# A change to a kernel

A Trainium2 kernel in Tile for eight cores. Each change is traced through the code before it is run; then its result is given, and at the end why.

## The inputs

From the reference program:

~~~python
D_MODEL = 1024
BATCH = 1
SEQ = 256
DEPTH = 2
CHUNK = 64
HEAD_DIM = 64
SWA_HEADS = 8
SWA_KV_HEADS = 2
SWA_WINDOW = 128
WINDOW_CHUNKS = SWA_WINDOW // CHUNK
NUM_BUCKETS = 32
MAX_DISTANCE = 128
GLA_HEADS = 4
GLA_DK = 64
GLA_DV = 128
GLA_GATE_RANK = 16
GLA_GATE_TAU = 16.0
CONV_CH = 512
CONV_K = 3
BRANCH_WIDTH = 512
N_BRANCH = 3
MEM_LEN = 256
X_HEADS = 4
X_HEAD_DIM = D_MODEL // X_HEADS
DENSE_FF = 2816
N_EXPERTS = 8
TOP_K = 2
EXPERT_FF = 3584
MOE_BLOCK = 128
N_DENSE = (DEPTH + 1) // 2
N_MOE = DEPTH // 2
LN_EPS = 1e-5
DEEPNORM_ALPHA = (2 * DEPTH) ** 0.25
DEEPNORM_BETA = (8 * DEPTH) ** -0.25
IN_SPLITS = [SWA_HEADS * HEAD_DIM, SWA_KV_HEADS * HEAD_DIM, SWA_KV_HEADS * HEAD_DIM,
             GLA_HEADS * GLA_DK, GLA_HEADS * GLA_DK, GLA_HEADS * GLA_DV, GLA_HEADS * GLA_DV, GLA_GATE_RANK,
             CONV_CH, CONV_CH, CONV_CH,
             N_BRANCH * D_MODEL]
D_IN = sum(IN_SPLITS)
kernel_name = 'hybrid_gated_swa_gla_conv_moe_deepnorm'
~~~

The reference program's inputs, by name, type and shape, before any split over the cores:

~~~text
x: bfloat16 [1, 256, 1024]
mem: bfloat16 [1, 256, 1024]
w_in: bfloat16 [2, 1024, 6928]
b_merge: bfloat16 [2, 3, 1024]
attn_sink: bfloat16 [2, 8]
rel_bias: bfloat16 [32, 8]
w_alpha2: bfloat16 [2, 16, 256]
b_alpha2: bfloat16 [2, 256]
gla_gain: bfloat16 [2, 512]
conv_w: bfloat16 [2, 3, 512]
w_branch: bfloat16 [2, 3, 512, 1024]
w_out: bfloat16 [2, 1024, 1024]
ln1_g: bfloat16 [2, 1024]
ln1_b: bfloat16 [2, 1024]
w_xq: bfloat16 [2, 1024, 1024]
w_xkv: bfloat16 [2, 1024, 2048]
w_xo: bfloat16 [2, 1024, 1024]
ln2_g: bfloat16 [2, 1024]
ln2_b: bfloat16 [2, 1024]
w_ff_gu: bfloat16 [1, 1024, 5632]
w_ff_d: bfloat16 [1, 2816, 1024]
w_router: bfloat16 [1, 1024, 8]
b_router: bfloat16 [1, 8]
w_e_gu: bfloat16 [1, 8, 1024, 7168]
w_e_d: bfloat16 [1, 8, 3584, 1024]
ln3_g: bfloat16 [2, 1024]
ln3_b: bfloat16 [2, 1024]
~~~

## The kernel

This version passes the check below. Parts that the changes do not touch are left out, as marked.

~~~python
import numpy as np
import ml_dtypes
import concourse.bass as bass
from concourse import mybir
BF = mybir.dt.bfloat16
F32 = mybir.dt.float32
F32R = mybir.dt.float32r
AF = mybir.ActivationFunctionType
OP = mybir.AluOpType
AX = mybir.AxisListType
MESH = ("core_a", "core_b", "hbm")
ALLG = [list(range(8))]
ALPHA = float(4 ** 0.25)
EPS = 1e-5
NB = 88
KO = (0, 2, 4, 6, 1, 3, 5, 7)
PACE = 100
DBG = None
def input_shard_spec():
    return {
        "b_merge": (None, None, MESH),
        "attn_sink": (None, MESH),
        "rel_bias": (None, MESH),
        "w_alpha2": (None, None, ("core_a", "core_b")),
        "b_alpha2": (None, ("core_a", "core_b")),
        "gla_gain": (None, MESH),
        "conv_w": (None, None, MESH),
        "w_branch": (None, None, None, MESH),
        "w_xq": (None, None, ("core_a", "core_b")),
        "w_xo": (None, ("core_a", "core_b"), "hbm"),
        "w_ff_d": (None, MESH, None),
        "w_e_gu": (None, MESH, None, None),
        "w_e_d": (None, MESH, None, None),
    }
def _bucket_onehot():
    rel = np.arange(-127, 64)
    nb, max_exact = 16, 8
    ret = (rel > 0).astype(np.int32) * nb
    n = np.abs(rel)
    large = max_exact + (np.log(np.maximum(n, 1) / max_exact) / np.log(128 / max_exact)
                         * (nb - max_exact)).astype(np.int32)
    large = np.minimum(large, nb - 1)
    b = ret + np.where(n < max_exact, n, large)
    oh = np.zeros((32, 192), np.float32)
    oh[b, np.arange(191)] = 1.0
    return oh
def kernel(tc, ins, outs):
    nc = tc.nc
    V, S, G, T, D = nc.vector, nc.scalar, nc.gpsimd, nc.tensor, nc.sync
    out = outs[0]
    dbg = DBG
    def mm(o, l, r, start, stop, pos=None):
        T.matmul(o, lhsT=l, rhs=r, start=start, stop=stop, tile_position=pos)
    def act(o, i, f, bias=0.0, scale=1.0, acc=None):
        S.activation(o, i, f, bias=bias, scale=scale, accum_out=acc)
    def stt(o, a, s, b, op0, op1, acc=None):
        V.scalar_tensor_tensor(o, a, s, b, op0, op1, accum_out=acc)
# ... lines 58 to 64 left out
    c_iota = np.tile(np.arange(1, 129, dtype=np.float32)[None], (128, 1))
# ... lines 66 to 75 left out
    c_f32 = np.concatenate([c_bones, c_lt, c_rep, c_ident, c_all], 1)
    d_bf = nc.inline_tensor(c_bf, name="cbf")
    d_f32 = nc.inline_tensor(c_f32, name="cf32")
    d_oh = nc.inline_tensor(_bucket_onehot().astype(ml_dtypes.bfloat16), name="coh")
    d_line = nc.dram_tensor("biasline", [64 * 192 + 64], BF)
    pid = D.partition_id()
    with tc.sbuf_pool(name="R1", bufs=1) as R1, \
            tc.sbuf_pool(name="R2", bufs=1) as R2, \
            tc.sbuf_pool(name="R3", bufs=1) as R3, \
            tc.sbuf_pool(name="sb", bufs=1) as sb, \
            tc.psum_pool(name="ps", bufs=8) as pp, \
            tc.manual_schedule(engines={mybir.EngineType.PE, mybir.EngineType.SP}):
        def ps(dtype=F32):
            return pp.tile([128, 512 if dtype == F32 else 1024], dtype, name="bank", tag="bank")
        def st(shape, dtype, name, tag=None, bufs=1):
            return sb.tile(shape, dtype, name=name, tag=tag or name, bufs=bufs)
        cnts = {}
        tbo = {}
        tbn = [5 * 16384]
        def tb(shape, dtype, key, at=None):
            n = int(np.prod(shape[1:])) * (2 if dtype == BF else 4)
            n = (n + 31) // 32 * 32
            if key not in tbo:
                if at is not None:
                    tbo[key] = tbo[at]
                else:
                    tbo[key] = tbn[0]
                    tbn[0] += n
                    assert tbn[0] <= 7 * 16384, (key, tbn[0])
            cnts[key] = cnts.get(key, -1) + 1
            return R1.tile(shape, dtype, name=f"{key}_{cnts[key]}", offset=tbo[key])
        d3o = {}
        d3n = [45056]
        def d3(shape, dtype, key, at=None):
            n = int(np.prod(shape[1:])) * (2 if dtype == BF else 4)
            if key not in d3o and at is not None:
                d3o[key] = d3o[at]
            if key not in d3o:
                d3o[key] = d3n[0]
                d3n[0] += n
                assert d3n[0] <= 56832, (key, d3n[0])
            cnts[key] = cnts.get(key, -1) + 1
            return R2.tile(shape, dtype, name=f"{key}_{cnts[key]}", offset=d3o[key])
        S.preload_act_table_set("natural_log_exp_and_others")
        for key, n in (("rc", 4096), ("rab", 4096), ("wbr", 2048), ("wbc", 2048), ("wfd2", 2048)):
            tbo[key] = tbn[0]
            tbn[0] += n
        cbf = st([128, 1088], BF, "cbf")
        cf = st([128, 520], F32, "cf")
        S.dma_start(out=cbf[:, 0:128], in_=d_bf[:, 0:128])
        ident, Umat, U128, Hm, Om, ones64 = (cbf[:, 0:128], cbf[:, 128:256], cbf[:, 256:384], cbf[:, 384:512],
                                             cbf[:, 512:640], cbf[:, 640:704])
        bones, ltm, rep, identf, allm = (cf[:, 0:128], cf[:, 128:256], cf[:, 256:384],
                                                 cf[:, 384:512], cf[:, 512:520])
        iota1 = cbf[:, 704:704 + NB]
        Esel = [cbf[:, 832:960], cbf[:, 960:1088]]
        xtok = R1.tile([128, 2, 1024], BF, name="xtok", offset=0)
        for tt in range(2):
            S.dma_start(out=xtok[:, tt, :], in_=ins["x"][0, tt * 128:(tt + 1) * 128, :])
        S.dma_start(out=cbf[:, 128:1088], in_=d_bf[:, 128:1088])
        xg = st([128, 256], BF, "xg")
        rb = st([32, 1], BF, "rb")
        oh = st([32, 192], BF, "oh")
        with nc.allow_non_contiguous_dma(reason="tiny parameter vectors"):
            S.dma_start(out=rb[:], in_=ins["rel_bias"][:, :])
        S.dma_start(out=oh[:], in_=d_oh[:, :])
        def ldw(o, i):
            D.dma_start(out=o, in_=i)
            D.nop(cycle_cnt=PACE)
        def load_win(l):
            W = R3.tile([128, 8, 1104], BF, name=f"win{l}", offset=0)
            src = ins["w_in"][l]
            def ld(c0, n, off):
                kk = 8 if n == 16 or (l == 0 and n == 64) else 4 if n == 64 or l == 0 else 2
                for k in range(0, 8, kk):
                    D.dma_start(out=W[:, k:k + kk, c0:c0 + n], in_=src[k * 128:(k + kk) * 128, bass.ds(off, n)].rearrange("(k p) c -> p k c", p=128))
# ... lines 152 to 172 left out
        def load_small(name, shape, src, eng=None):
            t = st(shape, BF, name)
            (eng or G).dma_start(out=t[:], in_=src)
            small[name] = t
            return t
        with nc.allow_non_contiguous_dma(reason="tiny parameter vectors"):
            wa = st([32, 2, 64], BF, "wa")
            G.dma_start(out=wa[0:16, :, :], in_=ins["w_alpha2"][:, :, :].rearrange("l r c -> r l c"))
# ... lines 181 to 183 left out
            sk = load_small("sk", [128, 2], ins["attn_sink"][:, :].rearrange("l o -> (o l)").partition_broadcast(128))
        def load_ln(idx, eng):
            t = st([128, 2, 256], BF, f"lnc{idx}", tag="lnc", bufs=2)
            for j, nm in enumerate(("g", "b")):
                src = ins[f"ln{idx % 3 + 1}_{nm}"][idx // 3].rearrange("(g c) -> g c", g=4)
                eng.dma_start(out=t[:, j, :], in_=src.unsqueeze(1).to_broadcast([4, 32, 256]))
            return t
        wr = st([128, 8, 8], BF, "wr")
        brt = st([32, 8], BF, "brt")
        bm = st([128, 2, 3], BF, "bm")
        with nc.allow_non_contiguous_dma(reason="tiny parameter vectors"):
            D.dma_start(out=bm[:], in_=ins["b_merge"][:, :, :].rearrange("l i p -> p l i"))
            D.dma_start(out=wr[:], in_=ins["w_router"][0].rearrange("(k p) e -> p k e", p=128))
# ... lines 197 to 203 left out
        V.memset(epst[:], EPS)
        onet = st([128, 1], F32, "onet")
        V.memset(onet[:], 1.0)
        xr = st([128, 8, 2, 4, 32], BF, "xr0", tag="xr")
        for tt in range(2):
            tp = ps(BF)
            for kt in range(8):
                T.transpose(tp[:, kt * 128:kt * 128 + 128], xtok[:, tt, kt * 128:kt * 128 + 128], ident)
            for g in range(4):
                for h in range(2):
                    src = tp[:, (2 * g + h) * 128:(2 * g + h) * 128 + 128].rearrange("p (r t) -> p r t", t=32)
                    (V.tensor_copy if (g + h) % 2 else S.copy)(xr[:, tt * 4:tt * 4 + 4, h, g, :], src)
        rbb = st([32, 64], BF, "rbb")
        V.tensor_copy(rbb[:], rb[:].to_broadcast([32, 64]))
        bl = ps()
        mm(bl[0:64, 0:192], rbb[:], oh[:], True, True)
        line = tb([64, 192], BF, "line", at="rab")
        V.tensor_copy(line[:], bl[0:64, 0:192])
        dl = d_line[:]
        S.dma_start(out=dl[0:64 * 192].rearrange("(p c) -> p c", p=64), in_=line[:])
        bias = R2.tile([128, 2, 128], BF, name="bias", offset=56832)
        biasb = tb([64, 128], BF, "biasb", at="wbc")
        skew = dl[63:63 + 64 * 191].rearrange("(p c) -> p c", c=191)[:, 0:128]
        S.dma_start(out=biasb[:], in_=skew)
        for h in range(2):
            for c in range(2):
                V.tensor_copy(bias[64 * h:64 * h + 64, c, :], biasb[:])
        V.memset(bias[0:64, 0, 0:64], -1e30)
        def load_wbr(l):
            t = tb([128, 8, 128], BF, "wbr")
            tcw = tb([64, 8, 128], BF, "wbc")
            for i in range(3):
                dst = t[64 * i:64 * i + 64, :, :] if i < 2 else tcw[:]
                for r in range(0, 8, 4):
                    D.dma_start(out=dst[:, r:r + 4, :],
                                in_=ins["w_branch"][l, i, r * 64:r * 64 + 256].rearrange("(r p) c -> p r c", p=64))
            return t, tcw
        def load_wout(l):
            t = R2.tile([128, 8, 1024], BF, name=f"wout{l}", offset=l * 16384)
            for k in range(8):
                for h in range(2):
                    ldw(t[:, k, h * 512:h * 512 + 512], ins["w_out"][l, k * 128:k * 128 + 128, h * 512:h * 512 + 512])
            return t
        GU6 = 3 * 16384
        GU4 = 4 * 16384
        def fold_load(l):
            wk = R1.tile([128, 8, 256], BF, name=f"wk{l}", offset=GU6)
            wv = R1.tile([128, 8, 256], BF, name=f"wv{l}", offset=GU6 + 4096)
            wq = R1.tile([128, 8, 256], BF, name=f"wq{l}", offset=GU6 + 8192)
            wo = R1.tile([128, 2, 512], BF, name=f"wo{l}", offset=GU6 + 12288)
# ... lines 254 to 256 left out
                            in_=ins["w_xkv"][l, k4 * 256:k4 * 256 + 256, bass.ds(p2 * 256, 256)].rearrange("(k p) c -> p k c", p=128))
            for k4 in range(4):
                D.dma_start(out=wq[:, k4 * 2:k4 * 2 + 2, :],
                            in_=ins["w_xq"][l, k4 * 256:k4 * 256 + 256, :].rearrange("(k p) c -> p k c", p=128))
            for k4 in range(4):
                D.dma_start(out=wv[:, k4 * 2:k4 * 2 + 2, :],
                            in_=ins["w_xkv"][l, k4 * 256:k4 * 256 + 256, bass.ds(p2 * 256 + 1024, 256)].rearrange("(k p) c -> p k c", p=128))
            for k in range(2):
                D.dma_start(out=wo[:, k, :], in_=ins["w_xo"][l, k * 128:k * 128 + 128, :])
            return wk, wv, wq, wo
        memT = R1.tile([128, 8, 256], BF, name="memT", offset=GU4)
        def mem_load():
            t = tb([128, 2, 1024], BF, "memt", at="rc")
            for h in range(2):
                D.dma_start(out=t[:, h, :], in_=ins["mem"][0, h * 128:h * 128 + 128, :])
            return t
        def mem_T(memt):
            for h in range(2):
                tp = ps(BF)
                for kt in range(8):
                    T.transpose(tp[:, kt * 128:kt * 128 + 128], memt[:, h, kt * 128:kt * 128 + 128], ident)
                (V.tensor_copy if h else S.copy)(memT[:, :, h * 128:h * 128 + 128], tp[:].rearrange("p (k m) -> p k m", k=8))
        def fold_tiles(l):
            o0 = GU4 + 4096
            kT = R1.tile([128, 2, 256], BF, name=f"kT{l}", offset=o0)
            vT = R1.tile([128, 2, 256], BF, name=f"vT{l}", offset=o0 + 1024)
            wqT = R1.tile([128, 2, 1024], BF, name=f"wqT{l}", offset=o0 + 2048)
            A = R2.tile([128, 8, 256], BF, name=f"A{l}", offset=32768 + l * 6144)
            B = R2.tile([128, 2, 512], BF, name=f"B{l}", offset=32768 + 4096 + l * 6144)
            return kT, vT, wqT, A, B
        def fold_kv(w, dst):
            b = ps()
            for db in range(2):
                for kt in range(8):
                    mm(b[:, db * 256:db * 256 + 256], w[:, kt, db * 128:db * 128 + 128], memT[:, kt, :], kt == 0, kt == 7)
            S.copy(dst[:].rearrange("p d m -> p (d m)"), b[:])
        def fold_qT(wq, wqT):
            for db in range(2):
                tq = ps(BF)
                for kt in range(8):
                    T.transpose(tq[:, kt * 128:kt * 128 + 128], wq[:, kt, db * 128:db * 128 + 128], ident)
                (V.tensor_copy if db else S.copy)(wqT[:, db, :], tq[:])
        def fold_A(A, wqT, kT):
            for hh in range(4):
                a = ps()
                for k in range(2):
                    kt = hh * 2 + k
                    for db in range(2):
                        mm(a[:, k * 256:k * 256 + 256], wqT[:, db, kt * 128:kt * 128 + 128], kT[:, db, :], db == 0, db == 1)
                (V.tensor_copy if hh % 2 else S.copy)(A[:, hh * 2:hh * 2 + 2, :].rearrange("p k m -> p (k m)"), a[:])
        def fold_B(B, vT, wo):
            for mh in range(2):
                a = ps()
                for db in range(2):
                    mm(a[:], vT[:, db, mh * 128:mh * 128 + 128], wo[:, db, :], db == 0, db == 1)
                (V.tensor_copy if mh else S.copy)(B[:, mh, :], a[:])
        def allgather(dst, src):
            with tc.collective(replica_groups=ALLG, shared_outs=[dst], sems=1) as cc:
                inc = cc.remote_dma_broadcast_einops(dst, src, remote_sem=cc.sems[0], repeat="R p f -> S p R f")
                cc.wait_inc(cc.sems[0], inc, acquire=[dst])
        def alltoall(dst, src, pat):
            with tc.collective(replica_groups=ALLG, shared_outs=[dst], sems=1) as cc:
                inc = cc.remote_dma_broadcast_einops(dst, src, remote_sem=cc.sems[0], rearrange=pat)
                cc.wait_inc(cc.sems[0], inc, acquire=[dst])
        def layer_norm(hps, xres, idx, need_f32=True):
            lnc = lncs[idx]
            r = st([128, 256], F32, "lr")
            stats = st([128, 2], F32, "lstats")
            stt(r[:], xres, ALPHA, hps, OP.mult, OP.add, acc=stats[:, 0:1])
            p = ps()
            act(p[:, 256:512], r[:], AF.Square, acc=stats[:, 1:2])
            mm(p[:, 0:2], bones, stats[:], True, True)
            nv = st([128, 1], F32, "lnv")
            V.tensor_scalar(nv[:], p[:, 0:1], p[:, 0:1], p[:, 1:2], OP.mult, OP.subtract)
            lg = st([128, 1], F32, "llg")
            act(lg[:], nv[:], AF.Ln, bias=epst[:], scale=-1.0)
            rs = st([128, 1], F32, "lrs")
            act(rs[:], lg[:], AF.Exp, scale=-0.5)
            t = st([128, 256], F32, "lt")
            stt(t[:], r[:], p[:, 0:1], lnc[:, 0, :], OP.subtract, OP.mult)
            xb = st([128, 256], BF, "xb")
            stt(xb[:], t[:], rs[:], lnc[:, 1, :], OP.mult, OP.add)
            xf = None
            if need_f32:
                xf = st([128, 256], F32, "xf", bufs=2)
                stt(xf[:], t[:], rs[:], lnc[:, 1, :], OP.mult, OP.add)
            if idx + 2 < 6:
                lncs[idx + 2] = load_ln(idx + 2, D)
            return xb, xf
        def transpose2(xb):
            tp = ps(BF)
            for h in range(2):
                T.transpose(tp[:, h * 128:h * 128 + 128], xb[:, h * 128:h * 128 + 128], ident)
            xT = st([128, 256], BF, "xT")
            S.copy(xT[:, 0:128], tp[:, 0:128])
            V.tensor_copy(xT[:, 128:256], tp[:, 128:256])
            return xT
        def sum8_psum(recv):
            p = ps()
            for r in range(8):
                mm(p[:, 0:256], ident, recv[:, r, :], r == 0, r == 7)
            return p
        def mixer(l, xr, W):
            def xk(kt):
                g, h = kt // 2, kt % 2
                return xr[:, :, h, g, :]
            def chm(c0, n):
                p = ps()
                for kt in KO:
                    mm(p[0:n, 0:256], W[:, kt, c0:c0 + n], xk(kt), kt == 0, kt == 7)
                return p
            p3 = chm(384, 80)
            blr = tb([32, 256], BF, "blr")
            V.memset(blr[:], 1.0)
            V.tensor_copy(blr[0:16, :], p3[64:80, 0:256])
            p0 = chm(0, 128)
            q = tb([64, 256], BF, "q")
            kp = tb([64, 320], BF, "kp")
            V.memset(kp[:, 0:64], 0.0)
            V.tensor_copy(q[:], p0[0:64, 0:256])
            S.copy(kp[:, 64:320], p0[64:128, 0:256])
            pz = ps()
            for tt in range(2):
                mm(pz[:, tt * 64:tt * 64 + 64], blr[0:17, tt * 128:tt * 128 + 128], wa[0:17, l, :], True, True)
            az = tb([128, 128], F32, "az")
            mz = tb([128, 128], F32, "mz")
            V.tensor_scalar(mz[:], pz[:, 0:128], 0.0, 2.0, OP.min, OP.mult)
            V.tensor_tensor(az[:], mz[:], pz[:, 0:128], OP.subtract)
            act(az[:], az[:], AF.Exp)
            act(az[:], az[:], AF.Ln, bias=onet[:])
            la = tb([128, 2, 64], BF, "la")
            stt(la[:].rearrange("p a b -> p (a b)"), mz[:], 0.5, az[:], OP.mult, OP.subtract)
            psc = ps()
            for c in range(4):
                par, tt = c % 2, c // 2
                mm(psc[64 * par:64 * par + 64, tt * 128:tt * 128 + 128], q[:, c * 64:c * 64 + 64],
                   kp[:, c * 64:c * 64 + 128], True, True, pos=(0, 64 * par))
            ptok = [ps(), ps()]
            for tt in range(2):
# ... lines 396 to 403 left out
            pgv = pg[:, 0:512].rearrange("p (a b) -> p a b", b=64)
            mm(pgv[:, 0:5:4, :], Umat, la[:], True, True)
            mm(pgv[:, 1:6:4, :], U128, la[:], True, True)
            for blk, ones in ((2, Hm), (3, Om)):
                mm(pgv[:, blk, :], U128, la[:, 0, :], True, False)
                mm(pgv[:, blk, :], ones, la[:, 1, :], False, True)
            eg = tb([128, 6, 64], F32, "eg")
            act(eg[:].rearrange("p a b -> p (a b)"), pg[:, 0:384], AF.Exp)
# ... lines 412 to 493 left out
            rg = tb([64, 256], F32, "rg")
            act(rg[:], pss[0:64, 0:256], AF.Ln, scale=1.0 / 128.0, bias=epst[0:64, :])
            act(rg[:], rg[:], AF.Exp, scale=-0.5)
            V.tensor_tensor(brs[:], brs[:], pog[0:64, 0:256], OP.mult)
            S.copy(yab[0:64, :], po[0:64, 0:256])
            V.tensor_tensor(yab[64:128, :], brs[:], rg[:], OP.mult)
            with tc.collective(replica_groups=ALLG, shared_outs=[rc[:], rab[:]], sems=2) as cc:
                i1 = cc.remote_dma_broadcast_einops(rc[:], yc[:], remote_sem=cc.sems[0], repeat="R p f -> S p R f")
                i2 = cc.remote_dma_broadcast_einops(rab[:], yab[:], remote_sem=cc.sems[1], repeat="R p f -> S p R f")
                cc.wait_inc(cc.sems[0], i1, acquire=[rc[:]])
                cc.wait_inc(cc.sems[1], i2, acquire=[rab[:]])
            pgt1 = chm(720, 128)
            pgt2 = chm(720 + 128, 128)
            for i, pgt in ((2, pgt0), (0, pgt1), (1, pgt2)):
                act(eg3[:, i, :], pgt[:, 0:256], AF.Exp, bias=nbm[:, l, i:i + 1], scale=-1.0)
                act(eg3[:, i, :], eg3[:, i, :], AF.Ln, bias=onet[:])
                act(eg3[:, i, :], eg3[:, i, :], AF.Exp, scale=-1.0)
            return rc, rab, eg3
        def merge(l, rc, rab, eg3, wbr, wbc, wout, fill=None):
            pc = ps()
            for r in range(8):
                mm(pc[:, 0:256], wbc[:, r, :], rc[:, r, :], r == 0, r == 7, pos=(0, 0))
            m = d3([128, 256], F32, "m")
            V.tensor_tensor(m[:], pc[:, 0:256], eg3[:, 2, :], OP.mult)
            pa, pb = ps(), ps()
            for r in range(8):
                mm(pa[:, 0:256], wbr[0:64, r, :], rab[0:64, r, :], r == 0, r == 7, pos=(0, 0))
                mm(pb[:, 0:256], wbr[64:128, r, :], rab[64:128, r, :], r == 0, r == 7, pos=(64, 0))
            ma = d3([128, 256], F32, "ma")
            mb = d3([128, 256], F32, "mb")
            V.tensor_tensor(ma[:], pa[:, 0:256], eg3[:, 0, :], OP.mult)
            V.tensor_tensor(mb[:], pb[:, 0:256], eg3[:, 1, :], OP.mult)
            V.tensor_tensor(m[:], m[:], ma[:], OP.add)
            mT = d3([128, 256], BF, "mT")
            V.tensor_tensor(mT[:], m[:], mb[:], OP.add)
            rm = st([128, 8, 32], BF, f"rm{l}", tag="rm")
            alltoall(rm[:], mT[:], "R p (S t) -> S p R t")
            if fill:
                fill()
            ph = ps()
            for k in range(8):
                for g in range(4):
                    mm(ph[32 * g:32 * g + 32, 0:256], rm[:, k, :], wout[:, k, g * 256:g * 256 + 256], k == 0, k == 7, pos=(0, 32 * g))
            return ph
        def gather_xT(xb, nm):
            xr = st([128, 8, 2, 4, 32], BF, nm, tag="xr")
            xT = st([128, 256], BF, "xT")
            tp = ps(BF)
            with tc.collective(replica_groups=ALLG, shared_outs=[xr[:]], sems=2) as cc:
                incs = []
                for h in range(2):
                    T.transpose(tp[:, h * 128:h * 128 + 128], xb[:, h * 128:h * 128 + 128], ident)
                    (V.tensor_copy if h else S.copy)(xT[:, h * 128:h * 128 + 128], tp[:, h * 128:h * 128 + 128])
                    incs.append(cc.remote_dma_broadcast_einops(xr[:, :, h, :, :].rearrange("p r g t -> p r (g t)"), xT[:, h * 128:h * 128 + 128],
                                                               remote_sem=cc.sems[h], repeat="R p f -> S p R f"))
                for h in range(2):
                    cc.wait_inc(cc.sems[h], incs[h], acquire=[xr[:, :, h, :, :]])
            return xr
        def cross(l, xr, A, B, fill=None):
            psc = [ps(), ps()]
            for tt in range(2):
                for kt in KO:
                    for r in range(4):
                        mm(psc[tt][32 * r:32 * r + 32, 0:256], xr[:, tt * 4 + r, kt % 2, kt // 2, :], A[:, kt, :],
                           kt == 0, kt == 7, pos=(0, 32 * r))
            nm = st([128, 2], F32, "xnm")
            dn = st([128, 2], F32, "xdn")
            p = d3([128, 2, 256], F32, "xp", at="sbf")
            pb = d3([128, 2, 256], BF, "xpb", at="gv")
            pT = d3([128, 2, 256], BF, "xpT", at="kh")
            for tt in range(2):
                V.reduce_max(nm[:, tt:tt + 1], psc[tt][:, 0:256], axis=AX.X)
                V.tensor_scalar(nm[:, tt:tt + 1], nm[:, tt:tt + 1], -1.0 / 16.0, None, OP.mult)
                act(p[:, tt, :], psc[tt][:, 0:256], AF.Exp, bias=nm[:, tt:tt + 1], scale=1.0 / 16.0, acc=dn[:, tt:tt + 1])
                V.reciprocal(dn[:, tt:tt + 1], dn[:, tt:tt + 1])
                V.tensor_scalar(pb[:, tt, :], p[:, tt, :], dn[:, tt:tt + 1], None, OP.mult)
                tp = ps(BF)
                for mh in range(2):
                    T.transpose(tp[:, mh * 128:mh * 128 + 128], pb[:, tt, mh * 128:mh * 128 + 128], ident)
                (V.tensor_copy if tt else S.copy)(pT[:, :, tt * 128:tt * 128 + 128], tp[:, 0:256].rearrange("p (a b) -> p a b", a=2))
            pS = R3.tile([128, 8, 256], BF, name="pSx1", offset=0) if l else tb([128, 8, 256], BF, f"pSx{l}", at="rc")
            for s2 in range(4):
                py = ps()
                for s1 in range(2):
                    sl = s2 * 2 + s1
                    for mh in range(2):
                        for g in range(2):
                            o = 64 * mh + 32 * g
                            mm(py[o:o + 32, s1 * 256:s1 * 256 + 256], pT[:, mh, sl * 32:sl * 32 + 32],
                               B[:, mh, g * 256:g * 256 + 256], True, True, pos=(0, o))
                (V.tensor_copy if s2 % 2 else S.copy)(pS[:, 2 * s2:2 * s2 + 2, :].rearrange("p a b -> p (a b)"), py[:])
            pR = R3.tile([128, 8, 256], BF, name="pRx1", offset=4096) if l else tb([128, 8, 256], BF, f"pRx{l}", at="rab")
            alltoall(pR[:], pS[:], "R p S f -> S p R f")
            if fill:
                fill()
            ph = ps()
            for r in range(8):
                mm(ph[:, 0:256], Esel[r % 2], pR[:, r, :], r == 0, r == 7)
            return ph
        memt = mem_load()
        wbr0 = load_wbr(0)
# ... lines 595 to 599 left out
        wfg = R1.tile([128, 8, 704], BF, name="wfg", offset=2 * 16384)
        wfd01 = R1.tile([128, 2, 1024], BF, name="wfd01", offset=2 * 16384 + 11264)
# ... lines 602 to 611 left out
        def load_gu(j):
            t = R1.tile([128, 8, 2, 512], BF, name=f"gu{j}", offset=j * 16384)
            for k in range(8):
                for u in range(2):
                    ldw(t[:, k, u, :], ins["w_e_gu"][0, 0, k * 128:k * 128 + 128, u * 3584 + j * 512:u * 3584 + j * 512 + 512])
            gu[j] = t
# ... lines 618 to 620 left out
        kT1, vT1, wqT1, A1, B1 = fold_tiles(1)
        fw1 = fold_load(1)
        ph = merge(0, *mx0, *wbr0, wout0, fill=lambda: fold_kv(fw0[0], kT0))
# ... lines 624 to 626 left out
        wbr1 = load_wbr(1)
        wout1 = load_wout(1)
        x1b, x1f = layer_norm(ph[:, 0:256], xg[:], 0)
# ... lines 630 to 634 left out
        def fill0():
            fold_kv(fw1[0], kT1)
        ph = cross(0, xr, A0, B0, fill0)
        fold_qT(fw1[2], wqT1)
        x2b, x2f = layer_norm(ph[:, 0:256], x1f[:], 1)
        xr1 = gather_xT(x2b, "xr1")
        fold_A(A1, wqT1, kT1)
        hT = tb([128, 3, 256], BF, "hT", at="eg")
        for j in range(3):
            n = 128 if j < 2 else 96
            pgu = [ps(), ps()]
            for u in range(2):
                for kt in KO:
                    g, h = kt // 2, kt % 2
                    mm(pgu[u][0:n, 0:256], wfg[:, kt, u * 352 + j * 128:u * 352 + j * 128 + n], xr1[:, :, h, g, :], kt == 0, kt == 7)
            e = tb([128, 256], F32, f"ffe{j % 2}", at=("brs", "rg")[j % 2])
            act(e[0:n, :], pgu[0][0:n, 0:256], AF.Exp, scale=-1.0)
            act(e[0:n, :], e[0:n, :], AF.Ln, bias=onet[0:n, :])
            act(e[0:n, :], e[0:n, :], AF.Exp, scale=-1.0)
            V.tensor_tensor(e[0:n, :], pgu[0][0:n, 0:256], e[0:n, :], OP.mult)
            V.tensor_tensor(hT[0:n, j, :], e[0:n, :], pgu[1][0:n, 0:256], OP.mult)
        load_gu(2)
        pS = tb([128, 8, 256], BF, "pS0", at="rc")
        pds = [ps() for _ in range(4)]
        def ffd(o, sl, js):
            for j in js:
                n = 128 if j < 2 else 96
                for g in range(4):
                    mm(o[32 * g:32 * g + 32, :], hT[0:n, j, sl * 32:sl * 32 + 32],
                       wfdk[j][0:n, g * 256:g * 256 + 256], j == 0, j == 2, pos=(0, 32 * g))
# ... lines 665 to 667 left out
            ffd(pds[sl][:, 0:256], sl, (2,))
            (V.tensor_copy if sl % 2 else S.copy)(pS[:, sl, :], pds[sl][:, 0:256])
        for s2 in range(2, 4):
            p = ps()
            for s1 in range(2):
                ffd(p[:, s1 * 256:s1 * 256 + 256], s2 * 2 + s1, (0, 1, 2))
            (V.tensor_copy if s2 % 2 else S.copy)(pS[:, 2 * s2:2 * s2 + 2, :].rearrange("p a b -> p (a b)"), p[:])
        pR = tb([128, 8, 256], BF, "pR0", at="rab")
        alltoall(pR[:], pS[:], "R p S f -> S p R f")
        fold_kv(fw1[1], vT1)
        ph = sum8_psum(pR)
        fold_B(B1, vT1, fw1[3])
        x3b, x3f = layer_norm(ph[:, 0:256], x2f[:], 2)
        xr2 = gather_xT(x3b, "xr2")
        load_gu(3)
        load_gu(4)
        mx1 = mixer(1, xr2, W1)
        ph = merge(1, *mx1, *wbr1, wout1)
        x1b, x1f = layer_norm(ph[:, 0:256], x3f[:], 3)
        load_gu(5)
        load_gu(6)
        wdk = [None] * 28
        def load_wd(nm, k0, k1, off):
            t = R2.tile([128, k1 - k0, 1024], BF, name=nm, offset=off)
            for k in range(k0, k1):
                wdk[k] = t[:, k - k0, :]
                for h in range(2):
                    D.dma_start(out=wdk[k][:, h * 512:h * 512 + 512], in_=ins["w_e_d"][0, 0, k * 128:k * 128 + 128, h * 512:h * 512 + 512])
        load_wd("wda", 0, 16, 0)
        ph = cross(1, gather_xT(x1b, "xrc1"), A1, B1)
        x2b, x2f = layer_norm(ph[:, 0:256], x1f[:], 4)
        load_wd("wdb", 16, 28, 32768)
        xm = st([128, 8, 256], BF, "xm", tag="xr")
        xTf = st([128, 256], F32, "xTf", tag="lr")
        tpf = ps()
        for h in range(2):
            T.transpose(tpf[:, h * 128:h * 128 + 128], x2f[:, h * 128:h * 128 + 128], identf)
        V.tensor_copy(xTf[:], tpf[:, 0:256])
        pl = ps()
        for kt in range(8):
            g, h = kt // 2, kt % 2
            mm(pl[0:32, 0:8], xTf[:, h * 128 + g * 32:h * 128 + g * 32 + 32], wrf[:, kt, :], kt == 0, kt == 7)
        lg = st([32, 8], F32, "rlg")
        V.tensor_tensor(lg[:], pl[0:32, 0:8], brt[:], OP.add)
        m8 = st([32, 8], F32, "rm8")
        V.max(m8[:], lg[:])
        nm1 = st([32, 1], F32, "rnm1")
        V.tensor_scalar(nm1[:], m8[:, 0:1], -1.0, None, OP.mult)
        e8 = st([32, 8], F32, "re8")
        act(e8[:], lg[:], AF.Exp, bias=nm1[:])
        nume = st([32, 8], F32, "rnum")
        dn8 = st([32, 1], F32, "rdn")
        stt(nume[:], lg[:], m8[:, 1:2], e8[:], OP.is_ge, OP.mult, acc=dn8[:])
        V.reciprocal(dn8[:], dn8[:])
        comb = st([32, 8], F32, "comb")
        V.tensor_scalar(comb[:], nume[:], dn8[:], None, OP.mult)
        cwr = st([32, 8], F32, "cwr")
        with tc.collective(replica_groups=ALLG, shared_outs=[xm[:], cwr[:]], sems=2) as cc:
            i1 = cc.remote_dma_broadcast_einops(xm[:], x2b[:], remote_sem=cc.sems[0], repeat="R p f -> S p R f")
            i2 = cc.remote_dma_broadcast_einops(cwr[:], comb[:], remote_sem=cc.sems[1], rearrange="R p S -> S p R")
            cc.wait_inc(cc.sems[1], i2, acquire=[cwr[:]])
            cc.wait_inc(cc.sems[0], i1, acquire=[xm[:]])
        prp = ps()
        mm(prp[:, 0:8], rep[0:32, :], cwr[:], True, True)
        cwm = st([128, 8], F32, "cwm")
        V.tensor_copy(cwm[:], prp[:, 0:8])
        mask = st([128, 8], F32, "mask")
        rtot = st([128, 1], F32, "rtot")
        V.tensor_scalar(mask[:], cwm[:], 0.0, 0.0, OP.is_gt, OP.add, accum_out=rtot[:])
        pb_ = ps()
        mm(pb_[:, 0:1], ltm, rtot[:], True, True)
        base = st([128, 1], F32, "base")
        V.tensor_copy(base[:], pb_[:, 0:1])
        inc = st([128, 8], F32, "incl")
        zer = st([128, 8], F32, "zer")
        V.memset(zer[:], 0.0)
        V.tensor_tensor_scan(inc[:], mask[:], zer[:], base[:], OP.add, OP.add)
        posm = st([128, 8], BF, "posm")
        V.tensor_tensor(posm[:], inc[:], mask[:], OP.mult)
        pcn = ps()
        mm(pcn[0:8, 0:1], allm, rtot[:], True, True)
        cnti = st([8, 1], mybir.dt.int32, "cnti")
        V.tensor_copy(cnti[:], pcn[0:8, 0:1])
        pS = R3.tile([128, 8, 256], BF, name="pS1", offset=12544)
        def expert_block(b, first):
            oh8 = R3.tile([128, 8, NB], BF, name=f"oh{b}", offset=0)
            pm = posm
            if b:
                pm = st([128, 8], BF, f"posm{b}")
                V.tensor_scalar(pm[:], posm[:], -float(b * NB), None, OP.add)
            V.tensor_tensor(oh8[:], iota1.unsqueeze(1).to_broadcast([128, 8, NB]),
                            pm[:].unsqueeze(2).to_broadcast([128, 8, NB]), OP.is_equal)
            ohw = R3.tile([32, 8, NB], BF, name=f"ohw{b}", offset=2816)
            V.tensor_tensor(ohw[:], oh8[0:32, :, :], cwm[0:32, :].unsqueeze(2).to_broadcast([32, 8, NB]), OP.mult)
            xgT = R3.tile([128, 8, NB], BF, name=f"xgT{b}", offset=1408)
            pgs = [ps() for _ in range(4)]
            for h in range(2):
                for r in range(8):
                    for g in range(4):
                        mm(pgs[g][:, h * NB:h * NB + NB], xm[32 * g:32 * g + 32, r, h * 128:h * 128 + 128],
                           oh8[32 * g:32 * g + 32, r, :], r == 0, r == 7, pos=(32 * g, 0))
            for g in range(4):
                (V.tensor_copy if g % 2 else S.copy)(xgT[:, 2 * g:2 * g + 2, :].rearrange("p a b -> p (a b)"), pgs[g][:, 0:2 * NB])
            ohT = R3.tile([128, 8, 32], BF, name=f"ohT{b}", offset=4224)
            tpo = ps(BF)
            for r in range(8):
                T.transpose(tpo[0:NB, r * 32:r * 32 + 32], ohw[:, r, :], ident[0:32, 0:32])
            V.tensor_copy(ohT[0:NB, :, :].rearrange("p a b -> p (a b)"), tpo[0:NB, 0:256])
            hm = R3.tile([128, 28, NB], BF, name=f"hm{b}", offset=4736)
            for j in range(7):
                pgu = [ps(), ps()]
                for jj in range(4):
                    for u in range(2):
                        for kt in range(8):
                            mm(pgu[u][:, jj * NB:jj * NB + NB], gu[j][:, kt, u, jj * 128:jj * 128 + 128], xgT[:, kt, :], kt == 0, kt == 7)
                e = R3.tile([128, 4 * NB], F32, name=f"moe_e{b}_{j}", offset=9664 + (j % 2) * 1408)
                act(e[:], pgu[0][:, 0:4 * NB], AF.Exp, scale=-1.0)
                act(e[:], e[:], AF.Ln, bias=onet[:])
                act(e[:], e[:], AF.Exp, scale=-1.0)
                V.tensor_tensor(e[:], pgu[0][:, 0:4 * NB], e[:], OP.mult)
                V.tensor_tensor(hm[:, j * 4:j * 4 + 4, :].rearrange("p a b -> p (a b)"), e[:], pgu[1][:, 0:4 * NB], OP.mult)
            ysb = R3.tile([128, 1024], BF, name=f"ysb{b}", offset=0)
            py = [ps(), ps()]
            for k in range(28):
                for h in range(2):
                    mm(py[h][0:NB, :], hm[:, k, :], wdk[k][:, h * 512:h * 512 + 512], k == 0, k == 27)
            S.copy(ysb[0:NB, 0:512], py[0][0:NB, :])
            V.tensor_copy(ysb[0:NB, 512:1024], py[1][0:NB, :])
            for s2 in range(4):
                p = ps()
                for s1 in range(2):
                    for g in range(4):
                        mm(p[32 * g:32 * g + 32, s1 * 256:s1 * 256 + 256], ohT[0:NB, s2 * 2 + s1, :],
                           ysb[0:NB, g * 256:g * 256 + 256], True, True, pos=(0, 32 * g))
                dst = pS[:, 2 * s2:2 * s2 + 2, :].rearrange("p a b -> p (a b)")
                if first:
                    (V.tensor_copy if s2 % 2 else S.copy)(dst, p[:])
                else:
                    V.tensor_tensor(dst, dst, p[:], OP.add)
        pR = st([128, 8, 256], BF, "pR1")
        with tc.collective(replica_groups=ALLG, shared_outs=[pR[:]], sems=1) as cc:
            expert_block(0, True)
            cnt = nc.values_load(cnti[0:1, 0:1], min_val=0, max_val=256)
            with tc.If(cnt > NB):
                expert_block(1, False)
                with tc.If(cnt > 2 * NB):
                    expert_block(2, False)
            inc = cc.remote_dma_broadcast_einops(pR[:], pS[:], remote_sem=cc.sems[0], rearrange="R p S f -> S p R f")
            cc.wait_inc(cc.sems[0], inc, acquire=[pR[:]])
        ph = sum8_psum(pR)
        x3b, _ = layer_norm(ph[:, 0:256], x2f[:], 5, need_f32=False)
        xo = st([128, 8, 256], BF, "xo", tag="xr")
        allgather(xo[:], x3b[:])
        for g in range(4):
            (D if g % 2 else S).dma_start(out=out[0, :, g * 256:g * 256 + 256].rearrange("(r t) c -> t r c", t=32),
                                          in_=xo[32 * g:32 * g + 32, :, :])
        print("TB", tbn[0] - 5 * 16384, "D3", d3n[0] - 49152)
        if dbg is not None:
            dbg(locals())
~~~

## The check

Each version is built for the chip and then run in the instruction-level simulator with its race detector on. The run must end, and the outputs must be finite and agree with the reference within bounds. A version can fail by a data race, a semaphore race, a deadlock, NaN or inf, wrong values, a read of memory that it has not written, or a refusal by the build. The simulator fills memory that was never written with NaN and refuses most reads of bytes that still belong to an earlier tile. Tile gives a tile its slot at its first write; tiles of one tag take their slots in the order in which the code first writes them, while other ready work may be reordered; a deadlock over slots is found when the kernel is built. The race detector takes semaphore waits and drains, with what follows from them, as order. Queue order serves between TensorE's matmuls and transposes, except in the row-tile case below; on another engine it does not order a compute instruction's write after an earlier compute instruction's read, whatever the distance. It also counts as data races, when nothing orders them, two engines on one PSUM bank and 32-partition quadrant, reads included; two matmuls from different row tiles of one tiling mode into one bank and quadrant; and two Pool instructions in which different Q7 cores both read or both write the same 16 partitions, the cores being counted from each operand's start partition. A wait on an engine's compute instruction covers its earlier compute instructions. Most reads of SBUF or PSUM bytes last written under another tensor's name are refused, padding included.

## Change 1, to the kernel above

~~~diff
--- before.py
+++ after.py
@@ -14,7 +14,7 @@
 EPS = 1e-5
 NB = 88
 KO = (0, 2, 4, 6, 1, 3, 5, 7)
-PACE = 100
+PACE = 150
 DBG = None
 def input_shard_spec():
     return {
@@ -89,6 +89,10 @@
             return pp.tile([128, 512 if dtype == F32 else 1024], dtype, name="bank", tag="bank")
         def st(shape, dtype, name, tag=None, bufs=1):
             return sb.tile(shape, dtype, name=name, tag=tag or name, bufs=bufs)
+        def warm(n):
+            p = ps()
+            for _ in range(n):
+                mm(p[:, 0:512], ident, cbf[:, 0:512], True, True)
         cnts = {}
         tbo = {}
         tbn = [5 * 16384]
@@ -213,22 +217,7 @@
                 for h in range(2):
                     src = tp[:, (2 * g + h) * 128:(2 * g + h) * 128 + 128].rearrange("p (r t) -> p r t", t=32)
                     (V.tensor_copy if (g + h) % 2 else S.copy)(xr[:, tt * 4:tt * 4 + 4, h, g, :], src)
-        rbb = st([32, 64], BF, "rbb")
-        V.tensor_copy(rbb[:], rb[:].to_broadcast([32, 64]))
-        bl = ps()
-        mm(bl[0:64, 0:192], rbb[:], oh[:], True, True)
-        line = tb([64, 192], BF, "line", at="rab")
-        V.tensor_copy(line[:], bl[0:64, 0:192])
-        dl = d_line[:]
-        S.dma_start(out=dl[0:64 * 192].rearrange("(p c) -> p c", p=64), in_=line[:])
-        bias = R2.tile([128, 2, 128], BF, name="bias", offset=56832)
-        biasb = tb([64, 128], BF, "biasb", at="wbc")
-        skew = dl[63:63 + 64 * 191].rearrange("(p c) -> p c", c=191)[:, 0:128]
-        S.dma_start(out=biasb[:], in_=skew)
-        for h in range(2):
-            for c in range(2):
-                V.tensor_copy(bias[64 * h:64 * h + 64, c, :], biasb[:])
-        V.memset(bias[0:64, 0, 0:64], -1e30)
+        warm(4)
         def load_wbr(l):
             t = tb([128, 8, 128], BF, "wbr")
             tcw = tb([64, 8, 128], BF, "wbc")
@@ -266,7 +255,7 @@
             return wk, wv, wq, wo
         memT = R1.tile([128, 8, 256], BF, name="memT", offset=GU4)
         def mem_load():
-            t = tb([128, 2, 1024], BF, "memt", at="rc")
+            t = R2.tile([128, 2, 1024], BF, name="memt", offset=16384)
             for h in range(2):
                 D.dma_start(out=t[:, h, :], in_=ins["mem"][0, h * 128:h * 128 + 128, :])
             return t
@@ -318,14 +307,18 @@
             with tc.collective(replica_groups=ALLG, shared_outs=[dst], sems=1) as cc:
                 inc = cc.remote_dma_broadcast_einops(dst, src, remote_sem=cc.sems[0], rearrange=pat)
                 cc.wait_inc(cc.sems[0], inc, acquire=[dst])
-        def layer_norm(hps, xres, idx, need_f32=True):
+        def layer_norm(hps, xres, idx, need_f32=True, w0=0, w1=0):
             lnc = lncs[idx]
             r = st([128, 256], F32, "lr")
             stats = st([128, 2], F32, "lstats")
             stt(r[:], xres, ALPHA, hps, OP.mult, OP.add, acc=stats[:, 0:1])
             p = ps()
             act(p[:, 256:512], r[:], AF.Square, acc=stats[:, 1:2])
+            if w0:
+                warm(w0)
             mm(p[:, 0:2], bones, stats[:], True, True)
+            if w1:
+                warm(w1)
             nv = st([128, 1], F32, "lnv")
             V.tensor_scalar(nv[:], p[:, 0:1], p[:, 0:1], p[:, 1:2], OP.mult, OP.subtract)
             lg = st([128, 1], F32, "llg")
@@ -356,6 +349,23 @@
             for r in range(8):
                 mm(p[:, 0:256], ident, recv[:, r, :], r == 0, r == 7)
             return p
+        bias = R2.tile([128, 2, 128], BF, name="bias", offset=56832)
+        def make_bias():
+            rbb = st([32, 64], BF, "rbb")
+            V.tensor_copy(rbb[:], rb[:].to_broadcast([32, 64]))
+            bl = ps()
+            mm(bl[0:64, 0:192], rbb[:], oh[:], True, True)
+            line = tb([64, 192], BF, "line")
+            V.tensor_copy(line[:], bl[0:64, 0:192])
+            dl = d_line[:]
+            S.dma_start(out=dl[0:64 * 192].rearrange("(p c) -> p c", p=64), in_=line[:])
+            biasb = tb([64, 128], BF, "biasb")
+            skew = dl[63:63 + 64 * 191].rearrange("(p c) -> p c", c=191)[:, 0:128]
+            S.dma_start(out=biasb[:], in_=skew)
+            for h in range(2):
+                for c in range(2):
+                    V.tensor_copy(bias[64 * h:64 * h + 64, c, :], biasb[:])
+            V.memset(bias[0:64, 0, 0:64], -1e30)
         def mixer(l, xr, W):
             def xk(kt):
                 g, h = kt // 2, kt % 2
@@ -370,6 +380,8 @@
             V.memset(blr[:], 1.0)
             V.tensor_copy(blr[0:16, :], p3[64:80, 0:256])
             p0 = chm(0, 128)
+            if l == 0:
+                make_bias()
             q = tb([64, 256], BF, "q")
             kp = tb([64, 320], BF, "kp")
             V.memset(kp[:, 0:64], 0.0)
@@ -535,7 +547,7 @@
                 for g in range(4):
                     mm(ph[32 * g:32 * g + 32, 0:256], rm[:, k, :], wout[:, k, g * 256:g * 256 + 256], k == 0, k == 7, pos=(0, 32 * g))
             return ph
-        def gather_xT(xb, nm):
+        def gather_xT(xb, nm, w=0):
             xr = st([128, 8, 2, 4, 32], BF, nm, tag="xr")
             xT = st([128, 256], BF, "xT")
             tp = ps(BF)
@@ -546,6 +558,8 @@
                     (V.tensor_copy if h else S.copy)(xT[:, h * 128:h * 128 + 128], tp[:, h * 128:h * 128 + 128])
                     incs.append(cc.remote_dma_broadcast_einops(xr[:, :, h, :, :].rearrange("p r g t -> p r (g t)"), xT[:, h * 128:h * 128 + 128],
                                                                remote_sem=cc.sems[h], repeat="R p f -> S p R f"))
+                if w:
+                    warm(w)
                 for h in range(2):
                     cc.wait_inc(cc.sems[h], incs[h], acquire=[xr[:, :, h, :, :]])
             return xr
@@ -677,13 +691,13 @@
         fold_kv(fw1[1], vT1)
         ph = sum8_psum(pR)
         fold_B(B1, vT1, fw1[3])
-        x3b, x3f = layer_norm(ph[:, 0:256], x2f[:], 2)
-        xr2 = gather_xT(x3b, "xr2")
+        x3b, x3f = layer_norm(ph[:, 0:256], x2f[:], 2, w1=5)
+        xr2 = gather_xT(x3b, "xr2", 5)
         load_gu(3)
         load_gu(4)
         mx1 = mixer(1, xr2, W1)
-        ph = merge(1, *mx1, *wbr1, wout1)
-        x1b, x1f = layer_norm(ph[:, 0:256], x3f[:], 3)
+        ph = merge(1, *mx1, *wbr1, wout1, fill=lambda: warm(7))
+        x1b, x1f = layer_norm(ph[:, 0:256], x3f[:], 3, w0=3, w1=5)
         load_gu(5)
         load_gu(6)
         wdk = [None] * 28
@@ -694,8 +708,8 @@
                 for h in range(2):
                     D.dma_start(out=wdk[k][:, h * 512:h * 512 + 512], in_=ins["w_e_d"][0, 0, k * 128:k * 128 + 128, h * 512:h * 512 + 512])
         load_wd("wda", 0, 16, 0)
-        ph = cross(1, gather_xT(x1b, "xrc1"), A1, B1)
-        x2b, x2f = layer_norm(ph[:, 0:256], x1f[:], 4)
+        ph = cross(1, gather_xT(x1b, "xrc1", 5), A1, B1, lambda: warm(9))
+        x2b, x2f = layer_norm(ph[:, 0:256], x1f[:], 4, w0=3, w1=5)
         load_wd("wdb", 16, 28, 32768)
         xm = st([128, 8, 256], BF, "xm", tag="xr")
         xTf = st([128, 256], F32, "xTf", tag="lr")
@@ -727,6 +741,7 @@
             i2 = cc.remote_dma_broadcast_einops(cwr[:], comb[:], remote_sem=cc.sems[1], rearrange="R p S -> S p R")
             cc.wait_inc(cc.sems[1], i2, acquire=[cwr[:]])
             cc.wait_inc(cc.sems[0], i1, acquire=[xm[:]])
+        warm(8)
         prp = ps()
         mm(prp[:, 0:8], rep[0:32, :], cwr[:], True, True)
         cwm = st([128, 8], F32, "cwm")
@@ -752,9 +767,6 @@
         def expert_block(b, first):
             oh8 = R3.tile([128, 8, NB], BF, name=f"oh{b}", offset=0)
             pm = posm
-            if b:
-                pm = st([128, 8], BF, f"posm{b}")
-                V.tensor_scalar(pm[:], posm[:], -float(b * NB), None, OP.add)
             V.tensor_tensor(oh8[:], iota1.unsqueeze(1).to_broadcast([128, 8, NB]),
                             pm[:].unsqueeze(2).to_broadcast([128, 8, NB]), OP.is_equal)
             ohw = R3.tile([32, 8, NB], BF, name=f"ohw{b}", offset=2816)
@@ -809,9 +821,9 @@
             expert_block(0, True)
             cnt = nc.values_load(cnti[0:1, 0:1], min_val=0, max_val=256)
             with tc.If(cnt > NB):
-                expert_block(1, False)
-                with tc.If(cnt > 2 * NB):
-                    expert_block(2, False)
+                with tc.For_i(0, 2, 1):
+                    V.tensor_scalar(posm[:], posm[:], -float(NB), None, OP.add)
+                    expert_block(1, False)
             inc = cc.remote_dma_broadcast_einops(pR[:], pS[:], remote_sem=cc.sems[0], rearrange="R p S f -> S p R f")
             cc.wait_inc(cc.sems[0], inc, acquire=[pR[:]])
         ph = sum8_psum(pR)
~~~

### Trace

1. Hunks in the diff's order.
 - `PACE` goes from 100 to 150: the cycle count of the SP nop in `ldw`.
 - New `warm(n)`: one "bank" PSUM tile, n matmuls of `ident` by `cbf[:, 0:512]`.
 - The bias block leaves the start; `warm(4)` stands there.
 - `memt` moves from R1 (at "rc") to R2 offset 16384.
 - `layer_norm` gains `w0`, `w1`, with warms around the statistics matmul.
 - `make_bias()` takes the removed block; "line" and "biasb" lose their `at=`. `mixer` calls it for `l == 0` after `p0`.
 - `gather_xT` gains `w`, a warm inside its collective.
 - Callers pass warm counts; merge 1 and cross 1 get fills; `warm(8)` stands before `prp`.
 - `posm{b}` goes; blocks 1 and 2 become a two-trip `For_i` that lowers `posm` in place.

2. `ldw`: `D.nop(cycle_cnt=PACE)` changes no memory and no semaphore. It only spaces the SP loads further apart. Closed.

3. `warm` operands. The output `p[:, 0:512]` is fp32, 512 × 4 = 2048 bytes, exactly one bank, as the Trainium skill's PSUM page requires. The stationary operand is `cbf[:, 0:128]`, bf16, and the moving one has 512 bf16 columns. Who writes these bytes before the first `warm(4)`? `S.dma_start(out=cbf[:, 0:128], ...)` and `S.dma_start(out=cbf[:, 128:1088], ...)` stand earlier in the code, under the same name, and cover 0:512 together. The names `mm`, `ident` and `cbf` are bound before any call. Every matmul uses start=True, so stale written-bits do not matter, and nothing reads the result. The n writes lie on TensorE alone with one full-array tile, where queue order serves.

4. Can the bank ring of 8 lock? In `layer_norm` 3 the order of first writes is: `ph` (PE, earlier), `p` by `act(p[:, 256:512], ...)`, the w0 bank, then the w1 bank. PE is kept in program order. The w0 matmuls need `p` to have its slot first, and that ACT write needs `r`, which needs `ph`, whose matmuls are already ahead on PE. No edge returns to PE from there. A warm bank's only users are its own matmuls, so it frees without another engine. At most `ph`, `p` and two warm banks are new and live together. No cycle.

5. Does a warm disturb `p`? It has its own tile, and two live tiles never share a bank. `mm(p[:, 0:2], bones, ...)` still follows the ACT write of the same bank through Tile's bank dependency, and V reads after it. Closed by `p = ps()` inside `warm`.

6. `gather_xT`: the warm follows both transposes and both sends, before `cc.wait_inc`. It touches neither `xr`, `xT`, `tp` nor `cc.sems`, so the counts `incs[0]`, `incs[1]` stand. In `merge`, `fill()` runs after `alltoall` and before `ph = ps()`; in `cross` likewise. `rm` and `pR` are untouched by it.

7. `memt` in R2: 2 × 1024 × 2 = 4096 bytes, 16384 to 20480. Neighbours: wout0 ends at 16384, A0 starts at 32768, and wout1 covers 16384 to 32768. Does wout1 overwrite it too soon? `load_wout(1)` comes after `merge(0, ...)`, whose fill `fold_kv(fw0[0], kT0)` reads `memT`. So `mem_T(memt)` comes earlier in the code, and wout1's first write waits for the release of `memt`. The `mem_T` call itself is in left-out lines; the printed fill fixes its place well enough. All bytes of `memt` are written by the two loads.

8. Bias. Readers of `bias` are in left-out mixer lines, after `make_bias()`, since the scores `psc` are computed below the call. With `l == 0` the tile is filled once: four copies cover both 64-partition halves and both c, then the memset. Layer 1 reads the same tile, 56832 + 512 = 57344, above the d3 limit 56832. `rb` and `oh` were loaded at the start. `skew` reads at most dl[63 + 64·191 − 1] = dl[12286], inside the 64·192 = 12288 written elements. The write and the read of `d_line` keep their form, both through `dl`, a tracked access, and the read must wait for the write's completion. Nothing between them moved but the allocation of `bias`.

9. Waits that left with the old place: `line` shared "rab" and `biasb` shared "wbc". Now each has bytes of its own, 384 and 256, so `load_wbr(0)` no longer follows `biasb`. Growth is 640 bytes; the total for `assert tbn[0] <= 7 * 16384` cannot be formed from the printed lines. PE meets `mm(bl, ...)` after `p0`; it waits for V's `rbb`, which depends only on `rb`. No cycle.

10. The loop, values. Block 0 reads `posm` = 0 for unrouted tokens or 1..cnt, and iota1 is 1..88. For cnt = 100: trip 0 makes posm −88 or −87..12, and 1..12 match. Trip 1 makes them −176..−76, and nothing matches. For cnt = 200: trip 0 gives 1..88 for positions 89..176, trip 1 gives 1..24 for 177..200. Could cnt pass 264? `max_val=256`, and there are 256 tokens. Integers of magnitude at most 256 are exact in bf16, so repeated subtraction loses nothing.

11. Is an empty block finite? `xgT` is zero, so the gate is 0: exp gives 1, Ln(1+1), exp gives 0.5, product 0. `ysb` is 0 and `pS` gains 0. A core with cnt between 89 and 176 therefore gets a harmless extra trip.

12. Loop, memory. R3 per trip: oh 0–1408, xgT 1408–2816, ohw 2816–4224, ohT 4224–4736, hm 4736–9664, moe_e 9664–12480, pS from 12544. On trip 1 `oh1` is rewritten over `ysb1` bytes, and xgT likewise. Would a read meet the other name? `oh8` and `xgT` are fully written before their reads in each trip; `ohT` and `ysb` are written and read only on rows 0:NB. The write of `posm` in trip 1 follows trip 0's read across the back edge, whose drain and all-engine barrier order it; so too `pS`'s add. Before trip 0, Tile tracks block 0's read of `posm` and the in-place write.

13. Loop, control. 25 banks per trip pass through 8 slots as in block 0. The barrier needs all engines inside the `If`; `cnt` is one loaded value, so engines agree. The back edge resets Tile's semaphores while peers may already signal `cc.sems[0]`; no printed line puts that collective semaphore in the reset, and the send and wait stay outside the loop. The Trainium skill does not say how such a reset treats it.

14. Weighing. No step reached a fault. The riskiest new access is the in-place `V.tensor_scalar(posm[:], posm[:], -float(NB), ...)` in a loop under a runtime condition inside a collective; `with tc.For_i(0, 2, 1):` and its full back-edge barrier close it, and step 10 closes its values. Residual doubt lies with that nesting and the unformed TB sum. The forecast is that the version passes.

Verdict before the run: it passes the check (chance of passing: 77 in 100).

### Result

The version passed the check.

## Why change 1 passed

A near version deadlocked:

~~~text
concourse.bass_interp.DeadlockException: Deadlock detected!
Tile biasb_0_333 (needed by I-334, InstDMACopy from kernel.py::364) is waiting for a slot of tag 'offset=92160 bytes=256 bufs=1 align_bytes=32' of pool 'R1' (bufs=1); live tiles on the bytes of that tag's free slots: wbc_0_218.
Tile wk1_614 (needed by I-618, InstDMACopy from kernel.py::245) is waiting for a slot of tag 'offset=49152 bytes=4096 bufs=1 align_bytes=32' of pool 'R1' (bufs=1); all of that tag's slots are held by wk0_225.
If the tiles on a line above must be live at the same time, raise bufs= for their tag or give some of them another tag.
[cut]
~~~

From that version to this one:

~~~diff
--- before.py
+++ after.py
@@ -356,9 +356,9 @@
             bl = ps()
             mm(bl[0:64, 0:192], rbb[:], oh[:], True, True)
-            line = tb([64, 192], BF, "line", at="rab")
+            line = tb([64, 192], BF, "line")
             V.tensor_copy(line[:], bl[0:64, 0:192])
             dl = d_line[:]
             S.dma_start(out=dl[0:64 * 192].rearrange("(p c) -> p c", p=64), in_=line[:])
-            biasb = tb([64, 128], BF, "biasb", at="wbc")
+            biasb = tb([64, 128], BF, "biasb")
             skew = dl[63:63 + 64 * 191].rearrange("(p c) -> p c", c=191)[:, 0:128]
             S.dma_start(out=biasb[:], in_=skew)
~~~

The easiest place to break was the scratch for `biasb` once the bias work moved into `mixer`. `make_bias()` now runs for layer 0, after `wbr0 = load_wbr(0)` has written `tcw = tb([64, 8, 128], BF, "wbc")`. That tile stays live until `merge` reads `wbc[:, r, :]`. Those matmuls take `rc`, not `rab`, but `manual_schedule` keeps PE in program order, so they stand behind the mixer's attention matmuls, which need scores that use `bias` (the lines of that use are left out; that the build found a deadlock with `wbc_0_218` still live agrees with it).

With `at="wbc"`, `biasb` would wait for those bytes, while their last reader waits for `biasb`. The near version's message shows this: offset 92160 is "wbc" (81920 + 4096 + 4096 + 2048), and `wbc_0_218` is live there when I-334 needs `biasb_0_333`. The line on `wk1_614` is likely a consequence: `wk0_225` is freed by `fold_kv(fw0[0], kT0)` inside `merge`.

`biasb = tb([64, 128], BF, "biasb")` gives it 256 bytes of its own and removes the edge. `line` on "rab" is not named by the message.

The rule comes from the message: a tile waits for live tiles on its bytes, and a cycle of such waits is a build deadlock. The kernel before change 1 kept `at="wbc"` safely because `biasb` was read out before `load_wbr(0)` was called.

On a chip. No chip run of this version is shown, and a pass in the simulator leaves that open.

The trace in hindsight. Step 9 decided it, though only in part: it saw that `line` and `biasb` have bytes of their own (384 + 256 = 640), but did not say that sharing "wbc" would wait on a tile that lives until `merge(0, ...)`. Its cycle check covered only `rbb` and PE.



Step 7 leaned on the unseen `mem_T` call, step 8 on unseen readers of `bias`. The pass settles that the growth stays within the `tb` assert and that the build accepts the `For_i` inside the `If` inside the collective. Whether any core took the `If` in the run is not shown.

To carry over. When a block that borrows another tile's offset through `at=` is moved later, check whether the owner of those bytes is by then already loaded and is read only after the moved block's result. If so, and that read cannot run ahead of the result (by data, or by a fixed engine order such as `manual_schedule` gives PE here), the slot wait closes a cycle.
